# A change to a kernel

A Trainium2 kernel in Tile. Each change is traced through the code before it is run; then its result is given, and at the end why.

## The inputs

From the reference program:

~~~python
D_MODEL = 1024
BATCH = 1
SEQ = 1024
DEPTH = 1
DEC_BATCH = 8
DEC_SEQ = 8
PAST_LEN = 8192
PAGE_SIZE = 128
N_HEADS_A = 4
HEAD_K = 128
HEAD_V = 128
QK_W = N_HEADS_A * HEAD_K
WIDTH_A = N_HEADS_A * HEAD_V
QKV_W = 2 * QK_W + WIDTH_A
CONV_W = 4
CHUNK = 64
POOL_WINDOWS = (2, 4, 8, 16)
N_POOL_GROUPS = 4
POOL_GROUP = 128
WIDTH_B = N_POOL_GROUPS * POOL_GROUP
POOL_HIST = 15
D_FF = 4 * D_MODEL
EPS = 1e-6
IN_SPLITS = (QK_W, QK_W, WIDTH_A, WIDTH_A, N_HEADS_A, N_HEADS_A, WIDTH_B, D_MODEL, D_MODEL)
IN_W = 2 * QK_W + 2 * WIDTH_A + 2 * N_HEADS_A + WIDTH_B + 2 * D_MODEL
kernel_name = 'hybrid_gdn_pool_decoder_step'
_drawn_inputs = setup_inputs
def setup_inputs(seed: int = 0) -> dict:
    key = jax.random.key(seed)
    ks = jax.random.split(key, 24)
    f32 = jnp.float32
    def nrm(k, shape, scale):
        return jax.random.normal(k, shape, f32) * scale
    dt = jnp.exp(jax.random.uniform(ks[8], (DEPTH, N_HEADS_A), f32, math.log(1e-3), math.log(1e-1)))
    return {
        'x_prompt': nrm(ks[0], (BATCH, SEQ, D_MODEL), 1.0),
        'x_sample': nrm(ks[1], (DEC_BATCH, DEC_SEQ, D_MODEL), 1.0),
        'state_conv': nrm(ks[2], (DEPTH, DEC_BATCH, CONV_W - 1, QKV_W), 1.0),
        'state_pool': nrm(ks[3], (DEPTH, DEC_BATCH, POOL_HIST, WIDTH_B), 1.0),
        'state_ssm': nrm(ks[4], (DEPTH, DEC_BATCH, N_HEADS_A, HEAD_K, HEAD_V), 0.5),
        'w_in': nrm(ks[5], (DEPTH, D_MODEL, IN_W), D_MODEL ** -0.5),
        'w_conv': nrm(ks[6], (DEPTH, CONV_W, QKV_W), CONV_W ** -0.5),
        'a_log': jnp.log(jax.random.uniform(ks[7], (DEPTH, N_HEADS_A), f32, 1.0, 16.0)),
        'dt_bias': dt + jnp.log(-jnp.expm1(-dt)),
        'w_onorm': 1.0 + nrm(ks[9], (DEPTH, HEAD_V), 0.02),
        'w_pool_mix': nrm(ks[10], (DEPTH, N_POOL_GROUPS, POOL_GROUP, POOL_GROUP), POOL_GROUP ** -0.5),
        'pool_scale': 1.0 + nrm(ks[11], (DEPTH, WIDTH_B), 0.02),
        'w_a_out': nrm(ks[12], (DEPTH, WIDTH_A, D_MODEL), WIDTH_A ** -0.5),
        'w_b_out': nrm(ks[13], (DEPTH, WIDTH_B, D_MODEL), WIDTH_B ** -0.5),
        'w_o': nrm(ks[14], (DEPTH, D_MODEL, D_MODEL), D_MODEL ** -0.5),
        'g_attn': 1.0 + nrm(ks[15], (DEPTH, D_MODEL), 0.02),
        'g_mlp': 1.0 + nrm(ks[16], (DEPTH, D_MODEL), 0.02),
        'w_up': nrm(ks[17], (DEPTH, D_MODEL, D_FF), D_MODEL ** -0.5),
        'w_down': nrm(ks[18], (DEPTH, D_FF, D_MODEL), D_FF ** -0.5),
        'g_final': 1.0 + nrm(ks[19], (D_MODEL,), 0.02),
    }
def setup_inputs(seed=0):
    import zlib
    import numpy as np
    out = dict(_drawn_inputs(seed))
    spreads = {}
    factors = {'w_onorm': 8.0, 'pool_scale': 6.136, 'g_mlp': 3.396, 'g_final': 2.846}
    for name, (base, spread) in spreads.items():
        noise = np.random.default_rng([zlib.crc32(name.encode()), seed]).standard_normal(out[name].shape)
        drawn = base * np.exp(spread * noise) if base else spread * noise
        out[name] = jnp.asarray(drawn.astype(out[name].dtype))
    for name, factor in factors.items():
        out[name] = (out[name] * factor).astype(out[name].dtype)
    return out
~~~

## The kernel

This version passes the check below. Parts that the changes do not touch are left out, as marked.

~~~python
from collections import deque
from heapq import heappop, heappush
from contextlib import ExitStack
import numpy as np
import concourse.bass as bass
import concourse.tile as tile
from concourse import mybir
F32 = mybir.dt.float32
F32R = mybir.dt.float32r
BF16 = mybir.dt.bfloat16
I32 = mybir.dt.int32
AF = mybir.ActivationFunctionType
# ... lines 13 to 15 left out
P = 128
D = 1024
KD = D // P
NT = 1088
NP = 1024
TBS = [(0, 384), (384, 384), (768, 320)]
# ... lines 22 to 24 left out
EPS = 1e-6
WINS = (2, 4, 8, 16)
HIST = 15
CT, CB = 544, 272
G, ORDER = 8, (0, 3, 2, 1, 4, 5, 6)
MAGIC = 1597463007.0
# ... lines 31 to 35 left out
C_CNT = 1160
C_W = 1186
C_ID = C_W
def constants():
# ... lines 40 to 54 left out
    at = C_CNT
# ... lines 56 to 59 left out
class Builder:
# ... lines 61 to 63 left out
    def name(self, s):
        self.n += 1
        return f"{s}_{self.n}"
    def tr(self, out, in_, k=P):
        self.nc.tensor.transpose(out=out, in_=in_, identity=self.ident[0:k, 0:k])
    def rsqrt(self, x, cols):
        v = self.nc.vector
        y = self.sm.tile([P, cols], F32, name=self.name("rs"), tag=f"rs{cols}", bufs=4)
        t = self.sm.tile([P, cols], F32, name=self.name("rt"), tag=f"rt{cols}", bufs=2)
        v.tensor_scalar(out=y.bitcast(I32), in0=x.bitcast(I32), scalar1=-0.5, scalar2=MAGIC,
                        op0=ALU.mult, op1=ALU.add)
        for _ in range(3):
            v.tensor_mul(t, y, y)
            v.scalar_tensor_tensor(out=t, in0=t, scalar=-0.5, in1=x, op0=ALU.mult, op1=ALU.mult)
            v.scalar_tensor_tensor(out=y, in0=t, scalar=1.5, in1=y, op0=ALU.add, op1=ALU.mult)
        return y
# ... lines 80 to 86 left out
        for _ in range(3):
            v.scalar_tensor_tensor(out=t, in0=y, scalar=z, in1=y, op0=ALU.mult, op1=ALU.mult)
            v.scalar_tensor_tensor(out=y, in0=t, scalar=1.5, in1=y, op0=ALU.add, op1=ALU.mult)
    def load(self, src, kb, pool=None):
# ... lines 91 to 98 left out
    def weights(self, src, kb, hi=None, lo=None, raw=None, pool=None, early=False):
# ... lines 100 to 105 left out
            hi, lo = self.wtile("wh"), self.wtile("wl")
# ... lines 107 to 113 left out
    def wtile(self, tag):
# ... lines 115 to 117 left out
        return self.wp.tile([P, D], F32R, name=self.name(tag), tag=tag, bufs=2)
    def mm3(self, ps, wh, wl, xh, xl, first, last):
        mm = self.nc.tensor.matmul
        mm(ps, lhsT=wh, rhs=xh, start=first, stop=False)
        mm(ps, lhsT=wh, rhs=xl, start=False, stop=False)
        mm(ps, lhsT=wl, rhs=xh, start=False, stop=last)
# ... lines 124 to 129 left out
    def gemm_steps(self, w, sub, x, tb, nk=KD):
        n = TBS[tb][1]
        ps = self.psmm()
# ... lines 133 to 140 left out
    def drain(self, steps):
# ... lines 142 to 146 left out
    def pump(self, pe, side=0):
# ... lines 148 to 163 left out
    def build(self):
        tc, nc = self.tc, self.nc
        with ExitStack() as ctx, ExitStack() as ctx2:
            self.cp = ctx.enter_context(tc.tile_pool(name="cp", bufs=1))
            self.sm = ctx.enter_context(tc.tile_pool(name="sm", bufs=1))
            self.wp = ctx.enter_context(tc.tile_pool(name="wp", bufs=1))
# ... lines 170 to 191 left out
            with tc.tile_pool(name="p0", bufs=1, reuse_waits="tile") as self.p0:
                self.start()
            with tc.tile_pool(name="g", bufs=1, reuse_waits="tile") as self.g:
# ... lines 195 to 201 left out
                for kind in range(3):
                    self.drain(self.conv(0, kind, *self.first[kind][1:], qkv))
# ... lines 204 to 215 left out
            right = lambda nm, to: to.enter_context(tc.tile_pool(name=nm, bufs=1, side="right", reuse_waits="tile"))
            ctxx = ExitStack()
            self.X = right("X", ctxx)
            with tc.tile_pool(name="mx", bufs=1, side="right", reuse_waits="tile") as self.mx:
# ... lines 220 to 229 left out
            with tc.tile_pool(name="pu", bufs=1, space=PSUM, reuse_waits="tile") as self.pu:
# ... lines 231 to 240 left out
    def tmp(self):
        return self.st.tile([P, 544], F32, name=self.name("tmp"), tag="tmp", bufs=5)
    def start(self):
# ... lines 244 to 252 left out
        for t in range(NCH):
            rows = P if t < 8 else 64
            x = self.p0.tile([P, D], F32, name=self.name("x"), tag="x", bufs=9)
            src = a["x_prompt"][0, t * P:(t + 1) * P, :] if t < 8 else a["x_sample"].rearrange("b t d -> (b t) d")
# ... lines 257 to 263 left out
        ps = self.psch()
# ... lines 265 to 270 left out
        self.first = [self.weights(None, KD, raw=raws[0], early=True), self.weights(None, KD, raw=raws[1], early=True),
                      self.weights(None, KD, raw=raws[2], hi=extra[0], lo=extra[1], early=True)]
# ... lines 273 to 290 left out
        ps = self.psch()
# ... lines 292 to 308 left out
        ps = self.psch()
# ... lines 310 to 313 left out
        ps = self.psch()
# ... lines 315 to 325 left out
    def stats1(self, tb):
        nc, ss = self.nc, self.ss
        n = TBS[tb][1]
        tiles = self.tiles1(tb)
        rstd = self.sm.tile([P, 3], F32, name=self.name("rstd"), tag="rs3", bufs=4)
        for j, (t, rows) in enumerate(tiles):
            junk = self.p0.tile([P, D], BF16, name=self.name("junk"), tag="junk", bufs=1)
            nc.scalar.activation(out=junk[0:rows, :], in_=self.xt[t][0:rows, :], func=AF.Square,
                                 accum_out=ss[0:rows, t:t + 1])
            self.rsqrt1(rstd[0:rows, j:j + 1], ss[0:rows, t:t + 1], 1.0 / D, EPS)
        psr = self.psch()
        for j, (t, rows) in enumerate(tiles):
# ... lines 338 to 341 left out
    def norm1(self, tb):
        nc = self.nc
        t0, n = TBS[tb]
        tiles = self.tiles1(tb)
# ... lines 346 to 349 left out
        for k in range(KD):
# ... lines 351 to 359 left out
            if k % 4 == 0:
                xs = self.p0.tile([P, 4, 384], F32, name=self.name("xs"), tag="xs", bufs=2)
# ... lines 362 to 371 left out
    def gates(self):
        nc, a, v = self.nc, self.a, self.nc.vector
        A = self.g.tile([P, 512], F32, name="ga_", tag="o", bufs=2)
        B = self.g.tile([P, 512], F32, name="gb_", tag="o", bufs=2)
# ... lines 376 to 383 left out
        for tb, (t0, n) in enumerate(TBS):
# ... lines 385 to 390 left out
        ps = self.pstr()
        for c in range(NCH):
            rows = P if c < 8 else 64
# ... lines 394 to 431 left out
        ps = self.psch()
# ... lines 433 to 445 left out
        ps = self.psch()
# ... lines 447 to 453 left out
        ps = self.psch()
# ... lines 455 to 459 left out
    def projected(self, m, tag, w):
        R = self.rp.tile([P, 1115], F32, name=self.name("R"), tag=tag, bufs=2)
# ... lines 462 to 465 left out
    def keep(self, state, tb, ps):
        nc = self.nc
        _, R, Rs = state
        t0, n = TBS[tb]
# ... lines 470 to 535 left out
    def prepare(self, h, qkv):
# ... lines 537 to 540 left out
        rows = lambda t, w: t[0:P * 512].rearrange("(p c) -> p c", c=512)[:, 0:w]
# ... lines 542 to 562 left out
        for r, src in zip(out, (qkv[2], qkv[2], qkv[3])):
# ... lines 564 to 575 left out
        for _ in zip(*grow):
            self.pump(600, 600)
        return out
    def gt(self, tag, nb, bufs=2):
# ... lines 580 to 585 left out
        ps = self.pstr()
# ... lines 587 to 591 left out
    def products(self, h, qT, kT, c0, nb):
# ... lines 593 to 599 left out
        sq = self.sm.tile([P, 2, nb], F32, name=self.name("sqk"), tag=f"sqk{nb}", bufs=2)
# ... lines 601 to 608 left out
        def squares(src, which):
            ps = self.pstr()
            for i in range(nb):
                self.tr(bl(ps, i), ch(src, i))
            for i in range(nb):
                junk = g.tile([P, P], BF16, name=self.name("jk"), tag="jk", bufs=1)
                nc.scalar.activation(out=junk, in_=bl(ps, i), func=AF.Square, accum_out=sq[:, which, i:i + 1])
            return ps
        squares(qT, 0)
        ps = squares(kT, 1)
# ... lines 619 to 651 left out
        ps = self.pstr()
# ... lines 653 to 657 left out
        ps = self.pstr()
# ... lines 659 to 664 left out
        ps = self.pstr()
# ... lines 666 to 672 left out
        ps = self.pstr()
# ... lines 674 to 685 left out
        ps = self.pstr()
# ... lines 687 to 691 left out
        ps = self.pstr()
# ... lines 693 to 697 left out
    def chain(self, h, qT, kT, prep):
# ... lines 699 to 703 left out
        S = None
        for r in prep[0:2]:
            c0, nb, kd, vs, qk, U, br2, rq = (r[k] for k in ("c0", "nb", "kd", "vs", "qk", "U", "br2", "rq"))
            o = g.tile([P, 512], F32, name=self.name("o"), tag="o", bufs=2)
            for i in range(nb):
# ... lines 709 to 711 left out
                if c:
# ... lines 713 to 715 left out
                    rt = small("rt")
# ... lines 717 to 719 left out
                    nc.scalar.activation(out=qs, in_=p1[:, P:2 * P], func=AF.Copy, scale=self.eG[:, c, h:h + 1])
                    self.pump(1000, 1200)
                else:
                    rt = vs[:, b]
                p2 = self.psch()
                nc.tensor.matmul(p2[:, 0:P], lhsT=U[:, b], rhs=rt, start=True, stop=True)
# ... lines 726 to 730 left out
                Sn = small("S")
                if c:
                    v.scalar_tensor_tensor(out=Sn, in0=S, scalar=self.eGL[:, c, h:h + 1], in1=p3[:, 0:P],
# ... lines 734 to 736 left out
                S = Sn
# ... lines 738 to 744 left out
            self.side.appendleft(("out", self.normed(h, c0, nb, o, rq)))
        nc.gpsimd.dma_start(out=self.o["ssm_prompt"][0, 0, h], in_=S)
        while any(n == "out" for n, _ in self.side):
            self.pump(2000, 1000)
    def small(self, tag, bufs=2):
# ... lines 750 to 752 left out
    def samples(self, h, qT, kT, r):
# ... lines 754 to 759 left out
        v.tensor_copy(kq[:, :, 0, :], kT[:, NP:NT].rearrange("p (b t) -> p b t", t=8))
        v.tensor_copy(kq[:, :, 1, :], qT[:, NP:NT].rearrange("p (b t) -> p b t", t=8))
        yield 500
        ps = self.pstr()
# ... lines 764 to 775 left out
        for s in range(2):
            self.tr(p1[:, s * P:(s + 1) * P], kqS[:, s, :])
        rt = small("rs", 1)
        v.scalar_tensor_tensor(out=rt, in0=p1[:, 0:P], scalar=self.neG[:, 8, h:h + 1], in1=vs, op0=ALU.mult, op1=ALU.add)
        qs = small("qss", 1)
        nc.scalar.activation(out=qs, in_=p1[:, P:2 * P], func=AF.Copy, scale=self.eG[:, 8, h:h + 1])
        yield 300
        p2 = self.pstr()
        nc.tensor.matmul(p2[:, 0:P], lhsT=U, rhs=rt, start=True, stop=True)
# ... lines 785 to 804 left out
    def normed(self, h, c0, nb, o, rq):
        nc, v, g = self.nc, self.nc.vector, self.g
        so = self.sm.tile([P, nb], F32, name=self.name("so"), tag=f"so{nb}", bufs=2)
        for i in range(nb):
            junk = g.tile([P, P], BF16, name=self.name("jo"), tag="jo", bufs=1)
            nc.scalar.activation(out=junk, in_=o[:, i * P:(i + 1) * P], func=AF.Square, accum_out=so[:, i:i + 1])
        yield 100
        v.scalar_tensor_tensor(out=so, in0=so, scalar=1.0 / P, in1=rq[:, 1, :], op0=ALU.mult, op1=ALU.mult)
        v.tensor_scalar(out=so, in0=so, scalar1=EPS, scalar2=None, op0=ALU.add)
        f = self.rsqrt(so, nb)
# ... lines 815 to 819 left out
        ps = self.pstr()
        for i in range(nb):
            self.tr(ps[:, i * P:(i + 1) * P], o[:, i * P:(i + 1) * P])
        n = 64 if c0 == 8 else nb * P
        t = self.wide([512])
        nc.scalar.activation(out=t[:, 0:n], in_=ps[:, 0:n], func=AF.Copy, scale=self.honorm[:, 0:1])
        nc.sync.dma_start(out=self.on_d[h, :, c0 * P:c0 * P + n], in_=t[:, 0:n])
        yield 100
    def conv_out(self):
        nc = self.nc
        for q in range(3):
            ps = self.pstr()
            for j in range(4):
                self.tr(ps[0:27, j * P:(j + 1) * P], self.tails[:, q * 4 + j, :])
            t = self.g.tile([P, 512], F32, name=self.name("cvo"), tag="ot", bufs=2)
            nc.vector.tensor_copy(t[0:27, :], ps[0:27, :])
            cs = slice(q * 512, (q + 1) * 512)
            nc.gpsimd.dma_start(out=self.o["conv_prompt"][0, 0, :, cs], in_=t[0:3, :])
            nc.gpsimd.dma_start(out=self.o["conv_sample"][0, :, :, cs].rearrange("b t c -> (b t) c"), in_=t[3:27, :])
            yield 600
    def gate(self, dst, col, m):
        nc = self.nc
        w = self.weights(self.w_in(col + m * P), KD)
        for tb, (t0, n) in enumerate(TBS):
            ps = yield from self.gemm_steps(w, 0, self.hT, tb)
            t = self.tmp()
            nc.scalar.activation(out=t[:, 0:n], in_=ps, func=AF.Tanh, scale=0.5)
            if dst is self.tz_d:
                nc.vector.scalar_tensor_tensor(out=t[:, 0:n], in0=t[:, 0:n], scalar=1.0, in1=ps, op0=ALU.add,
                                               op1=ALU.mult)
            nc.sync.dma_start(out=dst[m, :, t0:t0 + n], in_=t[:, 0:n])
    def pool_branch(self):
# ... lines 852 to 858 left out
        def tick():
            nonlocal ticks
            ticks += 1
            if pend and pend[0][0] <= ticks and next(pend[0][1], None) is None:
                pend.popleft()
        for gi, win in reversed(list(enumerate(WINS))):
            cnt = C_CNT + sum(WINS[:gi]) - gi
            w = self.weights(self.w_in(2056 + gi * P), KD)
            A, B = self.big(), self.big()
# ... lines 868 to 871 left out
            for tb, (t0, n) in enumerate(TBS):
                ps = self.gemm(w, 0, self.hT, tb)
                np_ = min(n, NP - t0)
                nc.scalar.copy(out=A[:, HIST + t0:HIST + t0 + np_], in_=ps[:, 0:np_])
# ... lines 876 to 878 left out
            nc.gpsimd.tensor_copy(pt[:, gi, 0:15], A[:, NP:NP + 15])
            nc.gpsimd.tensor_copy(pt[:, gi, 15:79].rearrange("p (b t) -> p b t", t=8), As[:, :, HIST:23])
            L = HIST + NP
            src, srcs, step = A, As, 1
            other, others = B, Bs
            Cc = self.big() if win > 2 else None
            Cs = self.mx.tile([P, 8, 23], F32, name=self.name("Cs"), tag="As", bufs=4) if win > 2 else None
            while step < win:
                lo = 2 * step - 1
                v.tensor_tensor(out=other[:, lo:L], in0=src[:, lo:L], in1=src[:, lo - step:L - step], op=ALU.add)
                v.tensor_tensor(out=others[:, :, lo:23], in0=srcs[:, :, lo:23], in1=srcs[:, :, lo - step:23 - step],
                                op=ALU.add)
                if src is A:
                    src, srcs, other, others = other, others, Cc, Cs
                else:
                    src, srcs, other, others = other, others, src, srcs
                step *= 2
            pl = self.big()
            v.scalar_tensor_tensor(out=pl[:, win - 1:NP], in0=src[:, HIST + win - 1:L], scalar=1.0 / win,
                                   in1=A[:, HIST + win - 1:L], op0=ALU.mult, op1=ALU.subtract)
            v.tensor_tensor(out=pl[:, 0:win - 1], in0=src[:, HIST:HIST + win - 1], in1=C[:, cnt:cnt + win - 1],
                            op=ALU.mult)
            v.tensor_tensor(out=pl[:, 0:win - 1], in0=pl[:, 0:win - 1], in1=A[:, HIST:HIST + win - 1],
                            op=ALU.subtract)
            v.scalar_tensor_tensor(out=pl[:, NP:NT].rearrange("p (b t) -> p b t", t=8), in0=srcs[:, :, HIST:23],
                                   scalar=1.0 / win, in1=As[:, :, HIST:23], op0=ALU.mult, op1=ALU.subtract)
            pend.append((ticks + 3, self.pool_mix(gi, wm, pl)))
# ... lines 906 to 908 left out
        for f in self.rest:
            for i, _ in enumerate(f):
                if i % KD == KD - 1:
# ... lines 912 to 915 left out
        ps = self.psch()
        for gi in range(4):
            self.tr(ps[0:79, gi * P:(gi + 1) * P], pt[:, gi, :])
# ... lines 919 to 922 left out
    def pool_mix(self, gi, wm, pl):
        nc, v = self.nc, self.nc.vector
        hi, lo = self.big(F32R), self.big(F32R)
        for tb, (t0, n) in enumerate(TBS):
            ps = self.psch()
            nc.tensor.matmul(ps[:, 0:n], lhsT=wm[:, gi * P:(gi + 1) * P], rhs=pl[:, t0:t0 + n], start=True, stop=True)
            nc.scalar.activation(out=hi[:, t0:t0 + n], in_=ps[:, 0:n], func=AF.Copy, scale=self.p_scale(gi))
            v.scalar_tensor_tensor(out=lo[:, t0:t0 + n], in0=ps[:, 0:n], scalar=self.p_scale(gi),
                                   in1=hi[:, t0:t0 + n].bitcast(F32), op0=ALU.mult, op1=ALU.subtract)
# ... lines 932 to 934 left out
    def sub(self, tiles):
        return lambda k, tb: tuple(t[:, TBS[tb][0]:TBS[tb][0] + TBS[tb][1]] for t in tiles[k])
    def split(self, hi, lo, f, eng=None):
        self.nc.scalar.copy(out=hi, in_=f)
        (eng or self.nc.vector).tensor_tensor(out=lo, in0=f, in1=hi.bitcast(F32), op=ALU.subtract)
    def gate_z(self, h):
# ... lines 941 to 944 left out
        for tb, (t0, n) in enumerate(TBS):
            on, t = self.tmp(), self.tmp()
            nc.gpsimd.dma_start(out=on[:, 0:n], in_=self.on_d[h, :, t0:t0 + n])
            nc.gpsimd.dma_start(out=t[:, 0:n], in_=self.tz_d[h, :, t0:t0 + n])
            v.tensor_tensor(out=on[:, 0:n], in0=on[:, 0:n], in1=t[:, 0:n], op=ALU.mult)
            self.split(hi[:, t0:t0 + n], lo[:, t0:t0 + n], on[:, 0:n])
        self.oa.append((hi, lo))
    def outs(self):
# ... lines 953 to 955 left out
        for m in range(KD):
            w = self.weights([self.a[k][0, :, m * P:(m + 1) * P] for k in ("w_a_out", "w_b_out")], KD)
            for tb, (t0, n) in enumerate(TBS):
                u = []
                for i, (x, d) in enumerate(((self.oa, self.ta_d), (self.ob, self.tb_d))):
                    wk = [t[:, 4 * i:4 * i + 4, :] for t in w]
                    t = self.tmp()
                    nc.sync.dma_start(out=t[:, 0:n], in_=d[m, :, t0:t0 + n])
                    ps = self.gemm(wk, 0, self.sub(x), tb, 4)
                    v.scalar_tensor_tensor(out=t[:, 0:n], in0=t[:, 0:n], scalar=1.0, in1=ps, op0=ALU.add, op1=ALU.mult)
                    u.append(t)
                v.tensor_tensor(out=u[0][:, 0:n], in0=u[0][:, 0:n], in1=u[1][:, 0:n], op=ALU.add)
                for c in range(2):
                    lo, hi = max(t0, c * CT), min(t0 + n, (c + 1) * CT)
                    if lo < hi:
                        g = self.mg[c][m // 2]
                        at = slice(lo - c * CT, hi - c * CT)
                        self.split(g[0][:, m % 2, at], g[1][:, m % 2, at], u[0][:, lo - t0:hi - t0])
    def place(self, at, dt):
        pool, n = at
        return {"X": self.X, "Y": self.Y}[pool].tile([P, NT], dt, name=self.name("z"), tag=f"z{n}", bufs=1)
    def slot(self, until, dt=F32R):
        at = heappop(self.places)[1]
        heappush(self.places, (until, at))
        return self.place(at, dt)
    def pp(self, tag="b1"):
        return self.pu.tile([P, 2, 512], F32, name=self.name("pp"), tag=tag, bufs={"b1": 2}.get(tag, 1))
    def ppn(self):
        self.npp = getattr(self, "npp", -1) + 1
        return self.pp(("b1", "b2", "b1", "b3")[self.npp % 4])
    def halves(self, t):
        return t.rearrange("p (b t) -> p b t", b=2)
    def project(self, c):
        nc, v = self.nc, self.nc.vector
        ops = [tuple(self.slot(2 * q - 12).rearrange("p (k t) -> p k t", k=4) for _ in range(2)) for q in range(7)]
        self.B.append(ops)
        home = (self.fp, "tq") if c == 0 else (self.st, "acc")
        acc = home[0].tile([P, CT], F32, name=self.name("acc"), tag=home[1], bufs=1)
        cols = slice(c * CT, (c + 1) * CT)
        for i in range(KD):
            kt, j = i // 2, i % 2
            m = kt + 4 * j
# ... lines 998 to 1003 stand in the diff
                    xh, xl = (t[:, k % 2, b * CB:(b + 1) * CB] for t in self.mg[c][k // 2])
                    self.mm3(ps[:, b, 0:CB], w[0][:, k, :], w[1][:, k, :], xh, xl, k == 0, k == KD - 1)
            if c == 1 and i in (1, 4):
                self.norm2(0, self.acc0, i == 4)
            v.scalar_tensor_tensor(out=self.halves(x), in0=ps[:, :, 0:CB], scalar=0.5, in1=self.halves(x),
                                   op0=ALU.mult, op1=ALU.add)
            nc.gpsimd.dma_start(out=self.x1_d[m, :, cols], in_=x)
            if j == 0:
                F = self.fp.tile([P, 7, CB], F32, name=self.name("F"), tag="F", bufs=1)
            nc.scalar.activation(out=F[:, 2 * j:2 * j + 2, :], in_=self.halves(x), func=AF.Copy, scale=self.g_mlp(m))
            if i == 0:
                nc.scalar.activation(out=acc, in_=x, func=AF.Square)
            else:
# ... lines 1017 to 1035 stand in the diff
            self.acc1 = acc
    def norm2(self, c, acc, second):
        nc, v = self.nc, self.nc.vector
        cuts = [(b, j, min(P, CB - j * P)) for b in range(2) for j in range(3)]
        if not second:
            ss = self.sm.tile([P, 6], F32, name=self.name("ss2"), tag="ms6", bufs=2)
            v.memset(ss, 1.0)
            ps = self.pp()[:, 0, :]
            for n, (b, j, rows) in enumerate(cuts):
                nc.tensor.matmul(ps[0:rows, n:n + 1], lhsT=acc[:, b * CB + j * P:b * CB + j * P + rows],
                                 rhs=self.one, start=True, stop=True)
            for n, (b, j, rows) in enumerate(cuts):
                v.tensor_scalar(out=ss[0:rows, n:n + 1], in0=ps[0:rows, n:n + 1], scalar1=1.0 / D, scalar2=EPS,
                                op0=ALU.mult, op1=ALU.add)
            self.rstd2 = self.rsqrt(ss, 6)
            return
        ps = self.pp()
        for n, (b, j, rows) in enumerate(cuts):
            self.tr(ps[:, b, j * P:j * P + rows], self.rstd2[0:rows, n:n + 1].broadcast_to([rows, P]), rows)
        nc.scalar.copy(out=self.halves(self.rb[:, c * CT:(c + 1) * CT]), in_=ps[:, :, 0:CB])
    def a_raw(self, i):
        if not hasattr(self, "raws"):
            self.raws, self.aops, self.ss_ = {}, {}, {}
        if i < 16 and i not in self.raws:
            tag = ("wr", "wl")[i % 2]
            self.raws[i] = [self.wp.tile([P, 4, 256], F32, name=self.name("raw"), tag=tag, bufs=2) for _ in range(2)]
            for j, t in enumerate(self.raws[i]):
                self.nc.sync.dma_start(out=t, in_=self.a["w_up"][0, j * 512:(j + 1) * 512, i * 256:(i + 1) * 256]
                                       .rearrange("(k p) c -> p k c", p=P))
    def a_op(self, i, q):
        if i >= 16:
            return
        nc, v = self.nc, self.nc.vector
        half = lambda t, n: t[:, :, n * P:(n + 1) * P]
# ... lines 1070 to 1077 stand in the diff
        elif q == 4:
            v.tensor_tensor(out=S[2], in0=a11, in1=a21, op=ALU.subtract)
        elif q == 5:
            v.tensor_tensor(out=S[1], in0=a12, in1=S[1], op=ALU.subtract)
        src = (a11, a12, S and S[1], S and S[0], S and S[2], S and S[1], a22)[q]
        t = self.slot(q - 216 if i == 0 else 14 * (i - 16) + 2 * q + 2)
        hi, lo = (t[:, n * 512:(n + 1) * 512].rearrange("p (k c) -> p k c", k=4) for n in range(2))
        self.split(hi, lo, src)
        self.aops[i, q] = hi, lo
    def product(self, i, q, ps, c, first):
        ah, al = self.aops[i, q]
        bh, bl = self.B[c][q]
        mm, out = self.nc.tensor.matmul, ps[:, c, 0:CB]
        for k in range(4):
# ... lines 1092 to 1098 stand in the diff
        b1, b2, b3 = (self.pp(t) for t in ("b1", "b2", "b3"))
        c1, c16, c5, c167, h21 = (None,) * 5
        def run(q, ps, first):
            for c in cs:
                self.product(i, q, ps, c, first)
        def copied(ps, t=None):
            t = self.tmp() if t is None else t
            nc.scalar.copy(out=at(t), in_=ps[:, sl, 0:CB])
            return t
        def done(src, t, row, n):
            rb = self.rb.rearrange("p (c n t) -> p n c t", c=2, n=2)[:, n, sl, :]
            v.scalar_tensor_tensor(out=at(t), in0=src, scalar=0.0, in1=rb, op0=ALU.max, op1=ALU.mult)
            nc.scalar.activation(out=at(t), in_=at(t), func=AF.Square)
            if (row, n) != (0, 1):
                keep(t, (0, 1, 5)[row + n])
        def keep(t, q):
            nc.sync.dma_start(out=self.F_d[i, q].rearrange("p (c t) -> p c t", c=2)[:, sl, :], in_=at(t))
        def less(o, a, b, q):
            nc.gpsimd.tensor_tensor(out=at(o), in0=at(a), in1=at(b), op=ALU.subtract)
# ... lines 1118 to 1168 stand in the diff
                self.t += 2
                if q == 0:
                    self.a_raw(i + 2)
# ... lines 1172 to 1177 stand in the diff
    def plan_down(self):
        self.steps = []
        for g in range(G):
            order = [(0, 0), (0, 1), (1, 1), (1, 0)]
            for n, (c, pp) in enumerate(order if g % 2 == 0 else [(1 - c, pp) for c, pp in order]):
                if g and n == 0:
                    self.steps[-1][0].append(g)
                else:
                    self.steps.append(([g], c, pp))
        use, self.until, t = {}, {}, 0
        for gs, c, pp in self.steps:
            for n, q in enumerate(ORDER):
                for j, g in enumerate(gs):
                    for k in (("A", g, pp, q), ("B", g, c, q)):
                        use.setdefault(k, t + n * len(gs) + j)
                        self.until[k] = t + n * len(gs) + j + 1
            t += 7 * len(gs)
        self.end, self.bops, self.ev = t, {}, []
        at = lambda t, f, *args: self.ev.append((t, len(self.ev), f, args))
# ... lines 1197 to 1210 stand in the diff
            at(7 * n - 8, self.x_load, pp, c)
        at(self.end - 40, self.g_load)
        self.ev.sort(key=lambda e: e[:2])
        self.xs, self.ys, self.lows = {}, {}, {}
        self.events(-15)
    def events(self, t):
        while self.ev and self.ev[0][0] <= t:
            _, _, f, args = self.ev.pop(0)
            f(*args)
    def x_load(self, pp, c):
        for i in range(2):
            x = self.xs[pp, i, c] = self.slot(1e6, F32).rearrange("q (p t) -> q p t", p=2)
            for p in range(2):
                self.nc.sync.dma_start(out=x[:, p, :], in_=self.x1_d[4 * pp + 2 * p + i, :, c * CT:(c + 1) * CT])
    def da_raw(self, g, pp):
        tag = ("wr", "wl")[pp]
        r = [self.wp.tile([P, D], F32, name=self.name("raw"), tag=tag, bufs=2) for _ in range(2)]
        for j in range(2):
            src = self.a["w_down"][0, g * 512:(g + 1) * 512, pp * 512:(pp + 1) * 512]
            self.nc.sync.dma_start(out=r[j].rearrange("p (k c) -> p k c", k=2),
                                   in_=src.rearrange("(k j p) c -> j p k c", j=2, p=P)[j])
        self.raws[g, pp, "d"] = [[t.rearrange("p (n i c) -> p i n c", i=2, c=P)[:, i] for t in r] for i in range(2)]
    def da_sum(self, g, pp, q):
        po = self.nc.gpsimd
        (a11, a12), (a21, a22) = self.raws[g, pp, "d"]
        if (g, pp) not in self.ss_:
            if (g, pp) == (0, 0):
                t = self.fp.tile([P, 3, 512], F32, name=self.name("S"), tag="F", bufs=1)
                S = [t[:, n, :] for n in (0, 1, 2, 1)]
            else:
                t, u = (self.slot(9, F32) if g == 0 else
                        self.wp.tile([P, D], F32, name=self.name("S"), tag="wh", bufs=2) for _ in range(2))
                S = [z[:, n * 512:(n + 1) * 512] for z in (t, u) for n in range(2)]
            self.ss_[g, pp] = [s.rearrange("p (n c) -> p n c", c=P) for s in S]
        S = self.ss_[g, pp]
        if q == 3:
            po.tensor_tensor(out=S[0], in0=a21, in1=a22, op=ALU.add)
        elif q == 2:
            po.tensor_tensor(out=S[1], in0=S[0], in1=a11, op=ALU.subtract)
        elif q == 4:
            po.tensor_tensor(out=S[2], in0=a11, in1=a21, op=ALU.subtract)
        elif q == 5:
            po.tensor_tensor(out=S[3], in0=a12, in1=S[1], op=ALU.subtract)
    def da_op(self, g, pp, q):
        (a11, a12), (a21, a22) = self.raws[g, pp, "d"]
        S = self.ss_.get((g, pp), (None,) * 4)
        t = self.slot(self.until["A", g, pp, q])
        hi, lo = (t[:, n * 512:(n + 1) * 512].rearrange("p (n c) -> p n c", c=P) for n in range(2))
        f = (a11, a12, S[1], S[0], S[2], S[3], a22)[q]
        self.nc.scalar.copy(out=hi, in_=f)
        self.lows["A", g, pp, q] = hi, lo, f
        self.aops[g, pp, q] = [t.rearrange("p (k b) c -> p k b c", k=2) for t in (hi, lo)]
    def db_load(self, g, c, q):
        t = self.slot(self.until["B", g, c, q])
        hi, lo = (t[:, n * CT:(n + 1) * CT] for n in range(2))
        self.nc.sync.dma_start(out=lo.bitcast(F32).rearrange("p (k t) -> p k t", k=2),
                               in_=self.F_d[2 * g:2 * g + 2, q, :, c * CB:(c + 1) * CB].rearrange("k p t -> p k t"))
        self.bops[g, c, q] = hi, lo
    def db_op(self, g, c, q):
        hi, lo = self.bops[g, c, q]
        self.nc.scalar.copy(out=hi, in_=lo.bitcast(F32))
        self.lows["B", g, c, q] = hi, lo, lo.bitcast(F32)
# ... lines 1273 to 1281 stand in the diff
                ah, al = self.aops[g, pp, q]
                bh, bl = (t.rearrange("p (k t) -> p k t", k=2) for t in self.bops[g, c, q])
                for p in range(2):
                    for k in range(2):
                        for n, (l, r) in enumerate(((ah, bh), (ah, bl), (al, bh))):
                            nc.tensor.matmul(ps[:, p, 0:CB], lhsT=l[:, k, p, :], rhs=r[:, k, :],
                                             start=first and j + k + n == 0,
                                             stop=j == len(gs) - 1 and k == 1 and n == 2, skip_group_check=not first)
        def copied(ps):
            t = self.halves(self.tmp())
            nc.scalar.copy(out=t, in_=ps[:, :, 0:CB])
            return t
        def add(x, t, eng):
            eng.tensor_tensor(out=x, in0=x, in1=t, op=ALU.add)
        for q in ORDER:
            b = {0: b1, 3: b3, 2: b1, 1: b2, 4: b1, 5: b3, 6: b1}[q]
            run(q, b, q in (0, 1, 3))
            side()
            if q in (0, 2, 4):
                x = xv(*{0: (0, 0), 2: (0, 1), 4: (1, 1)}[q])
                add(x, copied(b), po)
# ... lines 1303 to 1379 stand in the diff
_OUTS = [("y_prompt", (1, 1024, 1024)), ("y_sample", (8, 8, 1024)), ("conv_prompt", (1, 1, 3, 1536)),
         ("pool_prompt", (1, 1, 15, 512)), ("ssm_prompt", (1, 1, 4, 128, 128)), ("conv_sample", (1, 8, 3, 1536)),
         ("pool_sample", (1, 8, 15, 512)), ("ssm_sample", (1, 8, 4, 128, 128))]
def kernel(**inputs):
    import concourse.bacc as bacc
    from concourse.bass_utils import run_bass_kernel_spmd
    nc = bacc.Bacc("TRN2", target_bir_lowering=False, num_devices=1)
    arrays = {f"in_{n}_dram": np.ascontiguousarray(inputs[n]) for n in _INS}
    arrays["in_consts_dram"] = constants()
# ... lines 1389 to 1394 left out
    return tuple(r.results[0][f"out_{n}_dram"] for n, _ in _OUTS)
~~~

## The check

Each version is built for the chip and then run in the instruction-level simulator with its race detector on. The run must end, and the outputs must be finite and agree with the reference within bounds. A version can fail by a data race, a semaphore race, a deadlock, NaN or inf, wrong values, a read of memory that it has not written, or a refusal by the build. The simulator fills memory that was never written with NaN and refuses most reads of bytes that still belong to an earlier tile. Tile gives a tile its slot at its first write; tiles of one tag take their slots in the order in which the code first writes them, while other ready work may be reordered; a deadlock over slots is found when the kernel is built.

## Change 1, to the kernel above

~~~diff
--- before.py
+++ after.py
@@ -998,6 +998,10 @@
             w = self.weights(self.a["w_o"][0, :, m * P:(m + 1) * P], KD)
             x = self.tmp()
             nc.sync.dma_start(out=x, in_=self.xT_d[m, :, cols])
+            if i == KD - 1 and c == 1:
+                self.a_raw(0)
+                for q in range(4):
+                    self.a_op(0, q)
             ps = self.ppn()
             for b in range(2):
                 for k in range(KD):
@@ -1017,19 +1021,17 @@
                 t = self.tmp()
                 nc.scalar.activation(out=t, in_=x, func=AF.Square)
                 nc.gpsimd.tensor_tensor(out=acc, in0=acc, in1=t, op=ALU.add)
-            if j == 1:
-                if i == KD - 1 and c == 1:
-                    self.a_raw(0)
-                    self.a_raw(1)
-                    self.a_op(0, 0)
-                    self.a_op(0, 1)
-                sub = lambda o, a, b: v.tensor_tensor(out=F[:, o, :], in0=F[:, a, :], in1=F[:, b, :], op=ALU.subtract)
+            sub = lambda o, a, b: v.tensor_tensor(out=F[:, o, :], in0=F[:, a, :], in1=F[:, b, :], op=ALU.subtract)
+            if j == 0:
                 sub(4, 1, 0)
+                todo = ((0, 0), (3, 4))
+            else:
                 sub(5, 3, 4)
                 sub(1, 3, 1)
                 sub(6, 2, 5)
-                for q, s in enumerate((0, 2, 5, 4, 1, 3, 6)):
-                    self.split(ops[q][0][:, kt, :], ops[q][1][:, kt, :], F[:, s, :])
+                todo = ((1, 2), (2, 5), (4, 1), (5, 3), (6, 6))
+            for q, s in todo:
+                self.split(ops[q][0][:, kt, :], ops[q][1][:, kt, :], F[:, s, :])
         if c == 0:
             self.acc0 = acc
         else:
@@ -1070,8 +1072,14 @@
         r0, r1 = self.raws[i]
         a11, a21, a12, a22 = half(r0, 0), half(r0, 1), half(r1, 0), half(r1, 1)
         if q == 2:
-            self.ss_[i] = self.fp.tile([P, 3, 512], F32, name=self.name("S"), tag="F", bufs=1)
-        S = [self.ss_[i][:, n, :].rearrange("p (k c) -> p k c", k=4) for n in range(3)] if q >= 2 else None
+            if i == 0:
+                t, u = (self.wp.tile([P, D], F32, name=self.name("S"), tag=g, bufs=2) for g in ("wh", "wl"))
+                S = [t[:, 0:512], t[:, 512:1024], u[:, 0:512]]
+            else:
+                t = self.fp.tile([P, 3, 512], F32, name=self.name("S"), tag="F", bufs=1)
+                S = [t[:, n, :] for n in range(3)]
+            self.ss_[i] = [t.rearrange("p (k c) -> p k c", k=4) for t in S]
+        S = self.ss_[i] if q >= 2 else None
         if q == 2:
             v.tensor_tensor(out=S[0], in0=a21, in1=a22, op=ALU.add)
             v.tensor_tensor(out=S[1], in0=S[0], in1=a11, op=ALU.subtract)
@@ -1092,7 +1100,7 @@
             for n, (l, r) in enumerate(((ah, bh), (ah, bl), (al, bh))):
                 mm(out, lhsT=l[:, k, :], rhs=r[:, k, :], start=first and k + n == 0, stop=k == 3 and n == 2,
                    skip_group_check=not first)
-    def up_pair(self, i, cs, side):
+    def up_pair(self, i, cs, side, late=False):
         nc, v = self.nc, self.nc.vector
         sl = slice(cs[0], cs[-1] + 1)
         at = lambda t: self.halves(t)[:, sl, :]
@@ -1118,51 +1126,62 @@
             keep(o, q)
         def plus(ps, t):
             v.tensor_tensor(out=at(t), in0=at(t), in1=ps, op=ALU.add)
+        before = (lambda q: None) if late else side
+        after = side if late else (lambda q: None)
         run(0, b1, True)
-        side(0)
+        before(0)
         c1 = copied(b1, self.fp.tile([P, CT], F32, name=self.name("tq"), tag="tq", bufs=1))
+        after(0)
         run(1, b2, True)
-        side(1)
+        before(1)
         plus(b2[:, sl, 0:CB], c1)
         done(at(c1), c1, 0, 0)
+        after(1)
         run(2, b1, False)
-        side(2)
+        before(2)
         c16 = copied(b1)
+        after(2)
         run(3, b3, True)
-        side(3)
+        before(3)
         c5 = copied(b3)
+        after(3)
         run(4, b1, False)
-        side(4)
+        before(4)
         c167 = copied(b1)
         plus(at(c167), c5)
         done(at(c5), c5, 1, 1)
+        after(4)
         run(5, b3, False)
-        side(5)
+        before(5)
         plus(b3[:, sl, 0:CB], c16)
         done(at(c16), c16, 0, 1)
         t2, t4 = (self.wp.tile([P, D], F32, name=self.name("t24"), tag="wh", bufs=2)[:, 0:CT] for _ in range(2))
         less(c167, c16, c1, 3)
         less(c16, c5, c16, 4)
         less(t2, c5, c167, 2)
+        after(5)
         run(6, b1, False)
-        side(6)
+        before(6)
         h21 = self.tmp()
         done(b1[:, sl, 0:CB], h21, 1, 0)
         less(t4, h21, t2, 6)
+        after(6)
     def up_all(self):
         def first(q):
             self.t += 1
-            if q + 2 < 7:
-                self.a_op(0, q + 2)
-            if q in (1, 4):
-                self.norm2(1, self.acc1, q == 4)
+            if q == 0:
+                self.a_raw(1)
+            if q < 3:
+                self.a_op(0, q + 4)
+            if q in (3, 5):
+                self.norm2(1, self.acc1, q == 5)
         def second(q):
             self.t += 1
             if q == 0:
                 self.a_raw(2)
             self.a_op(1, q)
         self.t = -224
-        self.up_pair(0, (0,), first)
+        self.up_pair(0, (0,), first, True)
         self.up_pair(0, (1,), second)
         for i in range(1, 16):
             def side(q):
@@ -1172,6 +1191,8 @@
                 self.a_op(i + 1, q)
                 if i == 14 and q == 3:
                     self.plan_down()
+                elif i == 14 and q == 6:
+                    self.events(self.t)
                 elif i == 15:
                     self.events(self.t)
             self.up_pair(i, (0, 1), side)
@@ -1197,14 +1218,15 @@
         for (kind, g, n, q), u in use.items():
             if kind == "B":
                 at(u - 13, self.db_load, g, n, q)
-                at(u - 6, self.db_op, g, n, q)
-                at(u - 5, self.low, "B", g, n, q)
+                e = 4 if (g, n) == (0, 0) else 0
+                at(u - 6 - e, self.db_op, g, n, q)
+                at(u - 5 - e, self.low, "B", g, n, q)
             else:
-                u = 2 * u - 8 if (g, n) == (0, 0) else u
+                u = 2 * u - 5 if (g, n) == (0, 0) else u
                 if q == 0:
                     at(u - 20, self.da_raw, g, n)
                 if 2 <= q < 6:
-                    at(max(u - 10, -12), self.da_sum, g, n, q)
+                    at(max(u - 10, -14), self.da_sum, g, n, q)
                 at(u - 6, self.da_op, g, n, q)
                 at(u - 5, self.low, "A", g, n, q)
         for n, (pp, c) in enumerate(((0, 0), (1, 0), (1, 1), (0, 1))):
@@ -1273,9 +1295,9 @@
     def low(self, *k):
         hi, lo, f = self.lows.pop(k)
         self.nc.vector.tensor_tensor(out=lo, in0=f, in1=hi.bitcast(F32), op=ALU.subtract)
-    def down_step(self, gs, c, pp, side):
+    def down_step(self, gs, c, pp, banks, side):
         nc, v, po = self.nc, self.nc.vector, self.nc.gpsimd
-        b1, b2, b3 = (self.pp(t) for t in ("b1", "b2", "b3"))
+        b1, b2, b3 = banks
         xv = lambda i, n: self.xs[pp, i, c][:, :, n * CB:(n + 1) * CB]
         def run(q, ps, first):
             for j, g in enumerate(gs):
@@ -1303,77 +1325,111 @@
             else:
                 add(xv(*{3: (1, 1), 1: (0, 0), 5: (0, 1), 6: (1, 0)}[q]), b[:, :, 0:CB], v)
     def down_all(self):
-        todo = []
         for n, (gs, c, pp) in enumerate(self.steps):
+            left = len(self.steps) - n
+            if left == 3:
+                self.outputs(c)
+                banks = [self.pp("b1"), self.pp("b1"), self.pp("b2")]
+                self.spare = [banks[1][:, h, :] for h in range(2)]
+            elif left == 2:
+                self.outputs(c)
+            pos = iter(range(7))
             def side():
                 self.t += len(gs)
                 self.events(self.t)
-                if todo:
-                    todo.pop(0)()
-            self.down_step(gs, c, pp, side)
-            if n == len(self.steps) - 3:
-                self.outputs(c)
-                todo.extend(lambda j=j, c=c: self.last_tile(c, j, (0, 1)) for j in range(5))
-                todo.append(lambda c=c: self.last_rstd(c))
-            elif n == len(self.steps) - 2:
-                self.outputs(c)
-                todo.extend(lambda j=j, c=c: (self.last_tile(c, j, (1,)), self.last_out(1 - c, j)) for j in range(5))
-        for f in todo:
-            f()
-        for j in range(5):
-            self.last_tile(c, j, (0,))
-        self.last_rstd(c)
-        for j in range(5):
-            self.last_out(c, j)
+                if left <= 3:
+                    self.last_side(left, next(pos))
+            if left > 3:
+                b = [self.pp(t) for t in ("b1", "b2", "b3")]
+            else:
+                b = [banks[0], banks[2], self.pp("b3")] if left == 3 else (
+                    [banks[2], self.pp("b1"), self.pp("b3")] if left == 2 else [b[1], self.pp("b2"), self.pp("b3")])
+            self.down_step(gs, c, pp, b, side)
+        rest = [self.pp("b2"), self.pp("b3")]
+        c = 0
+        bank = {3: self.spare[0], 4: self.spare[1], 0: rest[0][:, 0, :], 1: rest[0][:, 1, :], 2: rest[1][:, 0, :]}
+        for j in (3, 4, 0, 1, 2):
+            self.turned(c, j, 0, bank[j])
+        for j in (3, 4, 0, 1, 2):
+            self.squares(c, j, 0, bank[j], j in (4, 1))
+        for j in (3, 4):
+            self.times_g(c, j, 0, bank[j])
+        for n in range(4):
+            self.last_rstd(c, n)
+        for j in (3, 0, 1, 2, 4):
+            self.last_out(c, j, bank.get(j) if j < 3 else None, j == 4)
+    def last_side(self, left, pos):
+        if pos < 5:
+            c, s = {3: (1, 0), 2: (1, 1), 1: (0, 1)}[left]
+            bank = self.spare[pos % 2]
+            self.turned(c, pos, s, bank)
+            self.squares(c, pos, s, bank, False)
+            self.times_g(c, pos, s, bank)
+        elif left == 2:
+            self.last_rstd(1, 2 * pos - 10)
+            self.last_rstd(1, 2 * pos - 9)
+        if left == 1:
+            if pos < 5:
+                self.last_out(1, pos, None, pos % 2 == 1)
+            elif pos == 5:
+                self.last_rstd(0, -1)
     def g_load(self):
         self.gf = self.slot(1e6, F32)[:, 0:D]
         self.nc.gpsimd.dma_start(out=self.gf, in_=self.a["g_final"].unsqueeze(0).broadcast_to([P, D]))
     def outputs(self, c):
         sq = self.sm.tile([P, 2, 6], F32, name=self.name("sqf"), tag="sqf", bufs=2)
         self.nc.vector.memset(sq, 0.5)
-        self.ys[c] = sq, [self.slot(1e6, F32)[:, 0:D] for _ in range(5)], {}
-    def last_tile(self, c, j, halves):
+        self.ys[c] = sq, [self.slot(1e6, F32)[:, 0:D] for _ in range(5)]
+    def rows(self, j):
+        return min(P, CT - j * P)
+    def turned(self, c, j, s, bank):
+        for m in range(4):
+            self.tr(bank[0:self.rows(j), m * P:(m + 1) * P],
+                    self.xs[s, m % 2, c][:, m // 2, j * P:j * P + self.rows(j)])
+    def squares(self, c, j, s, bank, dve):
+        ps, sq = bank[0:self.rows(j), :], self.ys[c][0][0:self.rows(j), s, j:j + 1]
+        junk = self.tmp()[0:self.rows(j), 0:512]
+        self.nc.scalar.activation(out=junk, in_=ps, func=AF.Square, accum_out=sq)
+    def times_g(self, c, j, s, bank):
+        r, half = self.rows(j), slice(s * 512, (s + 1) * 512)
+        self.nc.vector.tensor_tensor(out=self.ys[c][1][j][0:r, half], in0=bank[0:r, :], in1=self.gf[0:r, half], op=ALU.mult)
+    def last_rstd(self, c, n):
+        v, sq = self.nc.vector, self.ys[c][0]
+        if n == -1:
+            v.tensor_scalar(out=sq[:, 1, :], in0=sq[:, 1, :], scalar1=1.0 / D, scalar2=EPS, op0=ALU.mult, op1=ALU.add)
+            return
+        if n == 0:
+            if c == 1:
+                self.last_rstd(c, -1)
+            x, y, t = (self.sm.tile([P, 6], F32, name=self.name(g), tag=g + "6", bufs=b)
+                       for g, b in (("ms", 2), ("rs", 4), ("rt", 2)))
+            v.scalar_tensor_tensor(out=x, in0=sq[:, 0, :], scalar=1.0 / D, in1=sq[:, 1, :], op0=ALU.mult, op1=ALU.add)
+            v.tensor_scalar(out=y.bitcast(I32), in0=x.bitcast(I32), scalar1=-0.5, scalar2=MAGIC, op0=ALU.mult, op1=ALU.add)
+            self.ys[c, "rstd"] = x, y, t
+            return
+        x, y, t = self.ys[c, "rstd"]
+        v.tensor_mul(t, y, y)
+        v.scalar_tensor_tensor(out=t, in0=t, scalar=-0.5, in1=x, op0=ALU.mult, op1=ALU.mult)
+        v.scalar_tensor_tensor(out=y, in0=t, scalar=1.5, in1=y, op0=ALU.add, op1=ALU.mult)
+    def last_out(self, c, j, bank, dve):
         nc, v = self.nc, self.nc.vector
-        sq, y, held = self.ys[c]
-        rows = min(P, CT - j * P)
-        if len(halves) == 2 or j % 2 == 0:
-            self.pair = self.pp() if halves != (0,) or j != 2 else self.pp("b2")
-        for s in halves:
-            ps = self.pair[0:rows, s if len(halves) == 2 else j % 2, :]
-            for m in range(4):
-                self.tr(ps[:, m * P:(m + 1) * P], self.xs[s, m % 2, c][:, m // 2, j * P:j * P + rows])
-        for s in halves:
-            ps = self.pair[0:rows, s if len(halves) == 2 else j % 2, :]
-            junk = self.tmp()[0:rows, 0:512]
-            nc.scalar.activation(out=junk, in_=ps, func=AF.Square, accum_out=sq[0:rows, s, j:j + 1])
-            half = slice(s * 512, (s + 1) * 512)
-            if halves == (0,):
-                held[j] = ps
-            else:
-                v.tensor_tensor(out=y[j][0:rows, half], in0=ps, in1=self.gf[0:rows, half], op=ALU.mult)
-    def last_rstd(self, c):
-        v, sq = self.nc.vector, self.ys[c][0]
-        x = self.sm.tile([P, 6], F32, name=self.name("msf"), tag="ms6", bufs=2)
-        v.tensor_tensor(out=x, in0=sq[:, 0, :], in1=sq[:, 1, :], op=ALU.add)
-        v.tensor_scalar(out=x, in0=x, scalar1=1.0 / D, scalar2=EPS, op0=ALU.mult, op1=ALU.add)
-        self.ys[c, "rstd"] = self.rsqrt(x, 6)
-    def last_out(self, c, j):
-        nc, v = self.nc, self.nc.vector
-        _, ys, held = self.ys[c]
-        rows = min(P, CT - j * P)
-        y, rstd = ys[j][0:rows, :], self.ys[c, "rstd"][0:rows, j:j + 1]
-        todo = slice(512, D) if held else slice(0, D)
-        nc.scalar.activation(out=y[:, todo], in_=y[:, todo], func=AF.Copy, scale=rstd)
-        if held:
-            v.scalar_tensor_tensor(out=y[:, 0:512], in0=held[j], scalar=rstd, in1=self.gf[0:rows, 0:512],
+        r = self.rows(j)
+        y, rstd = self.ys[c][1][j][0:r, :], self.ys[c, "rstd"][1][0:r, j:j + 1]
+        at = slice(512, D) if bank is not None else slice(0, D)
+        if dve:
+            v.tensor_scalar(out=y[:, at], in0=y[:, at], scalar1=rstd, scalar2=None, op0=ALU.mult)
+        else:
+            nc.scalar.activation(out=y[:, at], in_=y[:, at], func=AF.Copy, scale=rstd)
+        if bank is not None:
+            v.scalar_tensor_tensor(out=y[:, 0:512], in0=bank[0:r, :], scalar=rstd, in1=self.gf[0:r, 0:512],
                                    op0=ALU.mult, op1=ALU.mult)
         t0 = c * CT + j * P
-        n = max(0, min(rows, NP - t0))
+        n = max(0, min(r, NP - t0))
         if n:
             nc.sync.dma_start(out=self.o["y_prompt"][0, t0:t0 + n, :], in_=y[0:n, :])
-        if n < rows:
-            nc.sync.dma_start(out=self.o["y_sample"].rearrange("b t d -> (b t) d")[t0 + n - NP:t0 + rows - NP, :],
-                              in_=y[n:rows, :])
+        if n < r:
+            nc.sync.dma_start(out=self.o["y_sample"].rearrange("b t d -> (b t) d")[t0 + n - NP:t0 + r - NP, :],
+                              in_=y[n:r, :])
 _INS = ["x_prompt", "x_sample", "state_conv", "state_pool", "state_ssm", "w_in", "w_conv", "a_log", "dt_bias",
         "w_onorm", "w_pool_mix", "pool_scale", "w_a_out", "w_b_out", "w_o", "g_attn", "g_mlp", "w_up", "w_down",
         "g_final"]
~~~

### Trace

1. Hunks in diff order.
- `project`: on the last trip of c=1, `a_raw(0)` and `a_op(0, 0..3)` now come before the matmuls. `a_raw(1)` is removed. The `F` differences and splits are divided between j=0 and j=1.
- `a_op`: for i=0, S moves from `fp` tag "F" to two `wp` tiles, `t` (tag "wh") and `u` (tag "wl"), with `S[2] = u[:, 0:512]`.
- `up_pair`: gains `late`, which moves the side call after the copies.
- `up_all`: `first(0)` issues `a_raw(1)` and then `a_op(0, q + 4)`; norm2 moves to q=3 and 5.
- Pair 14 runs events at q=6. `plan_down` shifts some event times.
- `down_step` takes its banks from `down_all`. The final tiles are rewritten with `spare` banks, `turned`, `squares`, `times_g`, `last_rstd` and `last_out`.

2. `project` split map. The old order was q to s: 0-0, 1-2, 2-5, 3-4, 4-1, 5-3, 6-6. The new one does (0,0),(3,4) at j=0 and (1,2),(2,5),(4,1),(5,3),(6,6) at j=1. At j=0, rows 0 and 1 of F are written by the activation with `2 * j:2 * j + 2`, and `sub(4, 1, 0)` precedes the split of row 4. At j=1, `sub(1, 3, 1)` precedes the split of row 1. Every row is written before it is read, and the map is unchanged.

3. `S` for i=0. Is each part written before its reads? At q=2 S[0] and S[1] are written, both in `t`. S[2] is first written at q=4 by `v.tensor_tensor(out=S[2], in0=a11, in1=a21, ...)`. At q=5 S[1] is rewritten. Values are right. The consequence for slots is that `t` gets its "wh" slot inside `project`, while `u` has no write there and gets no slot until `a_op(0, 4)`.

4. Who writes tag "wl" between? In `first(0)`, with `late=True`, the order is `self.a_raw(1)`, then `self.a_op(0, 4)`. For i=1, `tag = ("wr", "wl")[i % 2]` is "wl", and `a_raw` makes two tiles of it with `bufs=2`, each written at once by `dma_start`. `i not in self.raws` is true, since `project` now loads only 0. The first-write order in "wl" is: project's last low weights, raw(1)[0], raw(1)[1], `u`. With two slots, raw(1) fills both, and `u` is the third.

5. When does a "wl" slot return? `u` waits for a release of raw(1)[0] or raw(1)[1].
- raw(1)[0] gives a11 and a21; its last reader is `a_op(1, 4)`, S[2] = a11 - a21 (a11 is also read at q=0 and 2, a21 at q=2).
- raw(1)[1] gives a12 and a22; its last reader is `a_op(1, 6)`.
So `u` needs at least `a_op(1, 4)` to have run. That call is written in `second(4)`, during pair (0, c=1).

6. Could the scheduler simply hoist `a_op(1, 0..4)` ahead? Their raw data is loaded, and S for i=1 sits in "F", which `project` has finished with. A possible obstacle is the output place: `t = self.slot(...)` pops the place with the smallest `until`. Tiles in a place have `bufs=1`, so the new tile waits for all readers of the earlier one.
`a_op(0, q)` pushes `until = q - 216`. In `second(q)`, `self.t` is -224+7+q+1 = q-216, exactly the tick when `a_op(1, q)` pops a place. The other places hold the 28 B operands, with `until` from -12 up. So, without spare places, `a_op(1, q)` takes the place of `a_op(0, q)`.

7. How many spare places could there be? The initial `self.places` is left out. A rough count bounds it: a place is 1088*4 = 4352 bytes per partition. Other printed residents are `wp` 6*4096 = 24576, tmp 5*2176 = 10880, `F` 7*272*4 = 7616, "tq" and "acc" 4352, and `rb` 4352 at 1088 columns. These total 51776. The Trainium skill gives about 208 KiB usable per partition; the remainder, about 161,100, holds at most 37 places. B takes 28, leaving at most 9 for A. Unseen lines could alter the layout, so this is an indication and not a proof.

8. The chain with 7 places:
- `a_op(0, 4)` writes S[2] in `u`, which needs a "wl" slot;
- the slot needs raw(1)[0] released, hence `a_op(1, 4)`;
- `a_op(1, 4)` splits into the place of `a_op(0, 4)`, whose tile must first be written and read;
- that write comes from S[2] in `u`.
The cycle closes on itself. The alternative slot, raw(1)[1], needs `a_op(1, 6)`, which needs the place of `a_op(0, 6)`; that tile of tag "z" is read by `product(0, 6)` into b1, accumulated after `product(0, 4)` in the same bank, again behind `a_op(0, 4)`.

9. Would one or two extra places break it? Then `a_op(1, 4)` would take the place of `a_op(0, 3)` or `a_op(0, 2)`, which is released only after the c=1 product. Those products would have to be hoisted above pair c=0's q=4: (0,3) needs "b3" (one buffer), held by pair c=0 until q=5, and (0,2) needs "b1" with a second buffer. Some such hoists are conceivable, so spare places could let the build escape. The printed ticks show no need of such spares.

10. `late` in `up_pair`: only one of `before` and `after` calls side, once per q, so `self.t` advances the same. norm2's second part at q=5 follows `done` for q=1, which reads `rb`; but `done` takes the c=0 half via `sl`, and `norm2(1, ...)` writes columns of c=1. No conflict.

11. Down banks. Left 3 uses b1a, b2, b3, with the spare in b1b. Left 2 uses banks[2] (b2), a new b1 (b1a after its last reader) and b3. Left 1 uses `b[1]` (that b1) and new b2, b3. `rest` takes b2 and b3 after step 1's reads. For g=7 the order is (1,0),(1,1),(0,1),(0,0), so left 3 transposes c=1 s=0, left 2 c=1 s=1 and left 1 c=0 s=1, each finished one step before. That holds.

12. `last_rstd`: for c=1, n=0 calls -1, which scales and adds EPS to row 1, then row 0 is added with 1/D; three Newton rounds follow. For c=0, -1 comes at pos 5, after the s=1 squares at pos 0 to 4. `memset` to 0.5 covers unwritten rows. The values agree with the old form.

13. Events: S(15)'s last use, `a_op(15, 6)`, precedes `events` at i=14 q=6 in the same side, so the new early `da_sum` on "F" follows it. No fault.

14. Weighing: the one serious finding is the "wl" inversion, where `u` is requested third behind two raw(1) tiles whose release lies behind `u`'s own product. The build would meet this when it schedules slots. Escape depends on the hidden lines. The forecast is a deadlock over slots.

Verdict before the run: it deadlocks (chance of passing: 8 in 100).

### Result

The version deadlocked.

~~~text
DeadlockException: Deadlock detected!
Tile S_1571_9072 (needed by I-9172, InstTensorTensor from kernel.py::1087) is waiting for a slot of tag 'wl' of pool 'wp' (bufs=2); all of that tag's slots are held by raw_1580_9168, raw_1581_9169.
If the tiles on a line above must be live at the same time, raise bufs= for their tag or give some of them another tag.
  line 1448, in kernel: with tile.TileContext(nc) as tc:
~~~

## Trying a fix

Steps 4, 5 and 8 found this fault: `u` is S_1571_9072, third in tag 'wl' (bufs=2) behind raw_1580_9168 and raw_1581_9169, whose releases lie behind `u`'s own product. A repair must write `u` ahead of both; exchanging the two calls in `first(0)` does so.

~~~diff
--- before.py
+++ after.py
@@ -1170,8 +1170,8 @@
         def first(q):
             self.t += 1
+            if q < 3:
+                self.a_op(0, q + 4)
             if q == 0:
                 self.a_raw(1)
-            if q < 3:
-                self.a_op(0, q + 4)
             if q in (3, 5):
                 self.norm2(1, self.acc1, q == 5)
~~~

Tag "wl" is now first written by `u`, then both tiles of `a_raw(1)`. `u` takes the older low-weight slot; the first raw tile takes the slot of the last low weights, and the second waits only for the split in `a_op(0, 4)`, which needs nothing of raw(1). `t` in "wh" already precedes `t2` and `t4`. Space is unchanged. The remaining risk is a fault in the rewritten end that this deadlock hid. Chance of passing: 77 in 100.

The patched version passed the check.

The run confirms that the exchange of the two calls is enough for the check; the patched version was not run on a chip. The patch cures the fault: `u` is first written ahead of raw(1). It gives up an early load of the second raw(1) tile, which now waits for the split in `a_op(0, 4)`. "whose releases lie behind `u`'s own product" guesses for the first raw tile: the place list is left out, and the message names no such link. "A repair must write `u` ahead of both" is too strict: `u` needs one slot, so a first write between the two raw tiles would also give it one.

## Why change 1 failed

The statement of the check gives part of it: a tile gets its slot at its first write, and tiles of one tag are first written in code order, so creating `u` at q = 2 reserves nothing; and `tc.manual_schedule()` around `up_all` keeps each engine in the written order, so the reads of the raw(1) tiles cannot run ahead of `a_op(0, 4)`. Before the change the sums for i = 0 lay in "F" of `fp`, and no sum tile shared a tag with raw(1).

On a chip. The build stops while the instructions are being ordered, so no program exists and nothing reaches a chip.

The trace in hindsight. The forecast of a deadlock was right. Step 4 decided it.

Step 8 has a false link: "the slot needs raw(1)[0] released, hence `a_op(1, 4)`" and then its split. The read of a11 and a21 there is the subtraction into S[2] in "F"; the split reads S[2], not the raw tile. Of the raw(1)[0] reads, the one that fills a place is in `a_op(1, 0)`. The raw(1)[1] branch stands, given seven places. Step 9 repeats the false link: it looks for a place for `a_op(1, 4)`, which the release of raw(1)[0] does not need. Step 14 puts the release of both raw tiles behind `u`'s own product, which for raw(1)[0] rests on the same link.

Step 13 has "S(15)'s last use, `a_op(15, 6)`": that call reads a22, and the last S read is in `a_op(15, 5)`. The order it argues for holds all the same.

Steps 6 to 9 rest on the left-out place list. The result settles step 9's doubt: the build found no escape. The patched version passed with that list untouched, so the order of first writes in "wl" was enough to decide it.

To carry over. When a tile moves to a shared tag, or the first writes of a tag change order, list that tag's first writes in code order, not the tile() calls. Check that for each tile at least one slot comes free without work that depends on that tile's own first write.
